# A change to a kernel

A Trainium2 kernel in raw Bass. Each change is traced through the code before it is run; then its result is given, and at the end why.

## The inputs

From the reference program:

~~~python
D_MODEL = 1024
BATCH = 1
SEQ = 1024
DEPTH = 1
DEC_BATCH = 1
DEC_SEQ = 64
PAST_LEN = 512
CHUNK = 64
D_A = 512
D_B = 512
CONV_A = 31
CONV_B = 3
D_FF = 2816
CONV_F = 3
D_IN = 2 * D_A + 3 * D_B + 2 * D_MODEL
RMS_EPS = 1e-6
LN_EPS = 1e-5
kernel_name = "gated_parallel_conv_streaming_encoder"
_drawn_inputs = setup_inputs
def setup_inputs(seed: int = 0) -> dict:
    key = jax.random.key(seed)
    ks = jax.random.split(key, 24)
    f32 = jnp.float32
    nrm = lambda k, shape, s: jax.random.normal(k, shape, f32) * s
    return {
        "x_prompt": nrm(ks[0], (BATCH, SEQ, D_MODEL), 1.0),
        "x_sample": nrm(ks[1], (DEC_BATCH, DEC_SEQ, D_MODEL), 1.0),
        "cache_conv_a": nrm(ks[2], (DEPTH, DEC_BATCH, CONV_A - 1, D_A), 0.5),
        "cache_conv_b": nrm(ks[3], (DEPTH, DEC_BATCH, CONV_B - 1, D_B), 0.5),
        "cache_ffn_conv": nrm(ks[4], (DEPTH, DEC_BATCH, CONV_F - 1, D_FF), 0.5),
        "norm1_g": 1.0 + nrm(ks[5], (DEPTH, D_MODEL), 0.02),
        "w_in": nrm(ks[6], (DEPTH, D_MODEL, D_IN), D_MODEL ** -0.5),
        "b_gate": nrm(ks[7], (DEPTH, 2 * D_MODEL), 0.02),
        "dw_a": nrm(ks[8], (DEPTH, CONV_A, D_A), CONV_A ** -0.5),
        "b_dw_a": nrm(ks[9], (DEPTH, D_A), 0.02),
        "ln_a_g": 1.0 + nrm(ks[10], (DEPTH, D_A), 0.02),
        "ln_a_b": nrm(ks[11], (DEPTH, D_A), 0.02),
        "w_a_out": nrm(ks[12], (DEPTH, D_A, D_MODEL), D_A ** -0.5),
        "dw_b": nrm(ks[13], (DEPTH, CONV_B, D_B), CONV_B ** -0.5),
        "w_b_out": nrm(ks[14], (DEPTH, D_B, D_MODEL), D_B ** -0.5),
        "w_o": nrm(ks[15], (DEPTH, D_MODEL, D_MODEL), D_MODEL ** -0.5),
        "norm2_g": 1.0 + nrm(ks[16], (DEPTH, D_MODEL), 0.02),
        "w_up": nrm(ks[17], (DEPTH, D_MODEL, 2 * D_FF), D_MODEL ** -0.5),
        "dw_f": nrm(ks[18], (DEPTH, CONV_F, D_FF), CONV_F ** -0.5),
        "w_down": nrm(ks[19], (DEPTH, D_FF, D_MODEL), D_FF ** -0.5),
        "final_g": 1.0 + nrm(ks[20], (D_MODEL,), 0.02),
    }
def setup_inputs(seed=0):
    import zlib
    import numpy as np
    out = dict(_drawn_inputs(seed))
    spreads = {}
    factors = {'b_gate': 8.0,
     'b_dw_a': 4.783,
     'ln_a_g': 7.39,
     'ln_a_b': 8.0,
     'norm2_g': 2.858,
     'final_g': 8.677,
     'cache_conv_b': 3.299}
    for name, (base, spread) in spreads.items():
        noise = np.random.default_rng([zlib.crc32(name.encode()), seed]).standard_normal(out[name].shape)
        drawn = base * np.exp(spread * noise) if base else spread * noise
        out[name] = __import__('jax').numpy.asarray(drawn.astype(out[name].dtype))
    for name, factor in factors.items():
        out[name] = (out[name] * factor).astype(out[name].dtype)
    return out
~~~

## The kernel

This version passes the check below. Parts that the changes do not touch are left out, as marked.

~~~python
from contextlib import ExitStack
import concourse.bass as bass
from concourse import mybir
F32 = mybir.dt.float32
F32R = mybir.dt.float32r
ALU = mybir.AluOpType
ACT = mybir.ActivationFunctionType
P = 128
CHUNKS = 3
def streaming_encoder(nc: bass.Bass, ins, outs):
    D = ins["x_prompt"].shape[2]
    NP = ins["x_prompt"].shape[1]
# ... lines 13 to 17 left out
    KD, KA, KB, KF = D // P, DA // P, DB // P, DF // P
# ... lines 19 to 23 left out
    CW = W // CHUNKS
# ... lines 25 to 30 left out
    NT = len(TILES)
    SW = NT * P
    T3 = NT // CHUNKS
    CUTS = [P0] + [P0 + T3 * P * c for c in range(1, CHUNKS)] + [W]
# ... lines 35 to 62 left out
    assert 2 * HN == W - P0 and HN % 4 == 0 and HN // 2 >= 256 and 2 * MW == D
# ... lines 64 to 80 left out
        pack_rows.append(sum(r for _, r in pack))
# ... lines 82 to 87 left out
    at = [-(-nc.sbuf_base // 64) * 64]
    def place(name, shape, dtype, offset=None):
        size = 4
        for s in shape[1:]:
            size *= s
        if offset is None:
            offset = at[0]
            at[0] += -(-size // 64) * 64
            assert at[0] <= nc.sbuf_usable_end
        return nc.alloc_sbuf_tensor_at(name, shape, dtype, offset=offset), offset
    h_hi, h_at = place("h_hi", [P, KD, W], F32R)
# ... lines 99 to 108 stand in the diff
    res, _ = place("res", [P, KD * W], F32)
    w_raw, w_raw_at = place("w_raw", [P, 2, KD * P], F32)
    w_hi, _ = place("w_hi", [P, 2, KD * P], F32R)
# ... lines 112 to 118 stand in the diff
    XHAT = 4
    assert XHAT * D <= U_AT
    out_rows, _ = place("out_rows", [P, NT, D], F32, h_at)
    cv = res[:, 0:KA * CVW].rearrange("p (c n) -> p c n", c=KA)
    EA = KA * CVW
    EB = EA + CVW
    EC = EB + SW
    bw_in, v_row, e_b, e_c = res[:, EA:EA + W], res[:, EB:EB + W], res[:, EB:EB + SW], res[:, EC:EC + SW]
    assert EC + SW <= KD * W and SW >= CVW
    packs = res[:, 0:4 * P].rearrange("p (k n) -> p k n", k=4)
    g1_row = res[:, EB:EB + D]
# ... lines 130 to 136 stand in the diff
        size = 4
        for n in shape[1:]:
            size *= n
        offset = here[0]
        if over is None:
            here[0] += -(-size // 32) * 32
            assert here[0] <= nc.sbuf_usable_end
        else:
            offset = over
        return nc.alloc_sbuf_tensor_at(name, shape, dtype, offset=offset), offset
    qk, qk_at = stack("qk", [P, 2, W], F32)
    qk_lo, _ = stack("qk_lo", [P, 2, W], F32R, qk_at)
    qt, qt_at = stack("qt", [P, 3, HN], F32)
    qt_lo, _ = stack("qt_lo", [P, 3, HN], F32R, qt_at)
    qb_hi, qb_at = stack("qb_hi", [P, 7, HN], F32R)
    sum7, _ = stack("sum7", [P, MH, HN], F32)
    wk, wk_at = stack("wk", [P, 4, MW], F32)
    wk_lo, _ = stack("wk_lo", [P, 4, MW], F32R, wk_at)
    ws, ws_at = stack("ws", [P, 3, MW], F32)
    ws_lo, _ = stack("ws_lo", [P, 3, MW], F32R, ws_at)
    wb_hi, wb_at = stack("wb_hi", [P, 7, MW], F32R)
    assert here[0] <= mid_at + 4 * KD * W
    wf_lo, _ = stack("wf_lo", [P, 2, KD * P], F32R, w_raw_at)
    here[0] = w_lo_at
    tf0, _ = stack("tf0", [P, W], F32)
    tf1, _ = stack("tf1", [P, W], F32)
    rb2_t, _ = stack("rb2", [P, W], F32)
    sum1, _ = stack("sum1", [P, MH, HN], F32)
    sum6, _ = stack("sum6", [P, MH, HN], F32)
    qf_hi, _ = stack("qf_hi", [P, 2, W], F32R, qk_at)
    qf_lo, _ = stack("qf_lo", [P, 2, W], F32R, qb_at)
    ac_t, _ = stack("ac", [P, W], F32, qt_at)
    wd_hi, _ = stack("wd_hi", [P, 2, D], F32R, wb_at)
    gf_t, _ = stack("gf_row", [P, D], F32, ws_at)
    sq_out, _ = stack("sq_out", [P, D], F32, h_at + 4 * NT * D)
    rb2, sl, ac, gf_row = rb2_t[:, :], tf1[:, :], ac_t[:, :], gf_t[:, :]
    wd_raw = wk[:, :, :].rearrange("p b c -> p (b c)")
# ... lines 174 to 179 stand in the diff
        return ap[:, first:first + count * step].rearrange("p (r c) -> p r c", c=step)[:, :, bass.ds(k, 1)]
    def col(name, k):
        return cols[:, bass.ds(C[name] + k, 1)]
    with ExitStack() as ctx:
        XYS = ctx.enter_context(nc.psum_tensor("XYS", [P, 2 * CHUNKS + 2, 512], F32))
        X, Y, S = XYS[:, 0:CHUNKS, :], XYS[:, CHUNKS:2 * CHUNKS, :], XYS[:, 2 * CHUNKS:, :]
        S_flat = S[:, :, :].rearrange("p b n -> p (b n)")
        def sem(name):
            return ctx.enter_context(nc.semaphore(name))
        x_in = [sem(f"x_in{s}") for s in range(3)]
        xr_in = [sem(f"xr_in{s}") for s in range(2)]
        params_in, g1_in, gf_in = sem("params_in"), sem("g1_in"), sem("gf_in")
        w_in = [sem("w_in0"), sem("w_in1")]
        wd_in = sem("wd_in")
        stored = sem("stored")
        x_out, y_out, s_out = sem("x_out"), sem("y_out"), sem("s_out")
        unit_done, down_done, s_full, xt_done = sem("unit_done"), sem("down_done"), sem("s_full"), sem("xt_done")
        whi_done, wlo_done = sem("whi_done"), sem("wlo_done")
        wdhi_done, wdlo_done, ws_done = sem("wdhi_done"), sem("wdlo_done"), sem("ws_done")
        qt_done, qbhi_done, qblo_done = sem("qt_done"), sem("qbhi_done"), sem("qblo_done")
        sums_zero, down_added, block_done = sem("sums_zero"), sem("down_added"), sem("block_done")
        hhi_done, hlo_done = sem("hhi_done"), sem("hlo_done")
        qhi_done, qlo_done = sem("qhi_done"), sem("qlo_done")
        const_done, mean_done, rs_done, pads_done = sem("const_done"), sem("mean_done"), sem("rs_done"), sem("pads_done")
        warm = sem("warm")
# ... lines 205 to 211 stand in the diff
        def last_wo(c):
            return (wo_part, c + 1) if c < CHUNKS - 1 else (unit_done, N_F)
        def last_wo_added(c):
            return (added_part, c + 1) if c < CHUNKS - 1 else (y_out, Y_F0)
        TURN_AT, TILE_AT = [0, 2 * CHUNKS], [CHUNKS - 1, CHUNKS + 1]
        def rows3(ap):
            return ap.rearrange("p (c n) -> p c n", c=CHUNKS)
        def bank(b):
            return b[:, :, 0:CW]
        B_STEPS = 8
        F_STEPS = 9
        def input_banks(t, rows):
            b = Y[:, 1:3, :] if t % 2 else S[:, :, :]
# ... lines 225 to 238 left out
        GB = GA + D
        block = ctx.enter_context(nc.Block())
        @block.sync
        def _(sp):
# ... lines 243 to 256 left out
            sp.dma_start(g1_row, ins["norm1_g"][0:1, :].to_broadcast([P, D])).then_inc(g1_in, 16)
# ... lines 258 to 314 left out
            sp.dma_start(gf_row, ins["final_g"].rearrange("(a d) -> a d", a=1).to_broadcast([P, D])).then_inc(gf_in, 16)
            n_out = 0
            sp.wait_ge(s_out, S_STATE + 1)
            for s, group in enumerate(("p", "s")):
                sp.dma_start(outs[f"new_conv_a_{group}"].rearrange("l b r (c p) -> (l b r c) p", p=P),
                             state_rows[0:HA * KA, s, :]).then_inc(stored, 16)
                sp.dma_start(outs[f"new_conv_b_{group}"].rearrange("l b r (c p) -> (l b r c) p", p=P),
                             state_rows[s * H * KB:(s + 1) * H * KB, 2, :]).then_inc(stored, 16)
            sp.wait_ge(s_out, S_FST + 1)
            for s, group in enumerate(("p", "s")):
                sp.dma_start(outs[f"new_ffn_conv_{group}"].rearrange("l b r (c p) -> (l b r c) p", p=P),
                             state_rows[s * H * KF:(s + 1) * H * KF, 3, :]).then_inc(stored, 16)
            for t, (g, r, rows, _) in enumerate(TILES):
                sp.wait_ge(y_done, t + 1)
                sp.dma_start(y_rows[g][r:r + rows, :], out_rows[0:rows, t, :]).then_inc(stored, 16)
            sp.wait_ge(stored, 16 * (6 + NT))
        @block.gpsimd
        def _(pool):
            pool.memset(ident[:, :], 0.0).then_inc(const_done, 1)
            pool.wait_ge(const_done, 1)
            pool.affine_select(out=ident[:, :], in_=ident[:, :], compare_op=ALU.not_equal, fill=1.0, base=0,
                               pattern=[[-1, P]], channel_multiplier=1).then_inc(const_done, 1)
            pool.memset(half, -0.5).then_inc(const_done, 1)
            pool.memset(ones[:, :], 1.0).then_inc(const_done, 1)
            for part in (h_hi, h_lo):
                pool.memset(part[:, :, 0:P0].bitcast(F32), 0.0).then_inc(const_done, 1)
            for part in (q_hi, q_lo):
                pool.memset(part[:, :, 0:P0].bitcast(F32), 0.0).then_inc(const_done, 1)
            pool.memset(u_in[:, :, 0:HA - P0], 0.0).then_inc(const_done, 1)
            def rms_of_rows(t, rows, base):
                pool.wait_ge(ss_done, base + t + 1)
                pool.tensor_scalar(ms[0:rows, t:t + 1], ss[0:rows, t:t + 1], 1.0 / D, RMS_EPS,
                                   ALU.mult, ALU.add).then_inc(mean_done, 1)
                pool.wait_ge(mean_done, base + t + 1)
                pool.tensor_tensor(rs[0:rows, t:t + 1], ms[0:rows, t:t + 1], half[0:rows, 0:1],
                                   ALU.pow).then_inc(rs_done, 1)
            for t, (_, _, rows, _) in enumerate(TILES):
                rms_of_rows(t, rows, 0)
            pool.wait_ge(b_step, B_STEPS * KB)
            pool.memset(e_b[:, CVW:SW], 0.0).then_inc(pads_done, 1)
            pool.wait_ge(s_out, S_VAR + 1)
            pool.tensor_tensor(r9, m9, half, ALU.pow).then_inc(rs_done, 1)
            pool.wait_ge(qlo_done, KB + 2 * KA)
            pool.memset(stream[:, :, 0:P0], 0.0).then_inc(pads_done, 1)
            pool.wait_ge(s_full, S_XT + NT - SKIP)
            pool.memset(sq2, 0.0).then_inc(stat_step, 1)
            pool.wait_ge(s_out, S_MS + 1)
            pool.tensor_tensor(r9, m9, half, ALU.pow).then_inc(rs_done, 1)
# ... lines 363 to 367 left out
            for t, (_, _, rows, _) in enumerate(TILES):
                pool.wait_ge(ss_done, NT + t + 1)
                pool.tensor_scalar(ms[0:rows, t:t + 1], ss[0:rows, t:t + 1], 1.0 / D, RMS_EPS,
                                   ALU.mult, ALU.add).then_inc(mean_done, 1)
                pool.wait_ge(mean_done, NT + t + 1)
                pool.tensor_tensor(rs[0:rows, t:t + 1], ms[0:rows, t:t + 1], half[0:rows, 0:1],
                                   ALU.pow).then_inc(rs_done, 1)
        @block.tensor
        def _(pe):
            def products(dst, w_at, a, cols, k, first, last):
                hi, lo = a
                for p, (w, act) in enumerate(((w_at[0], hi), (w_at[0], lo), (w_at[1], hi))):
                    done = pe.matmul(dst, w, act[:, k, cols[0]:cols[1]], start=(first and p == 0), stop=(last and p == 2))
                return done
# ... lines 382 to 385 left out
            def chunk(b, c, slot, k_tiles, hi, lo, before=None, cuts=None, pads=False, w_low=w_lo):
# ... lines 387 to 390 left out
                for k in range(k_tiles):
                    if before:
                        before(k)
                    last = products(b[:, c, start:start + cols[1] - cols[0]], unit_weights(slot, k, w_low), (hi, lo),
                                    cols, k, k == 0, k == k_tiles - 1)
                return last
            def unit(n0, per, i, free, uses, k_tiles, hi, lo, hooks=(), before=None, part=None, cuts=None, w_low=w_lo,
# ... lines 398 to 402 left out
                for c in order:
                    last = chunk(b, c, slot, k_tiles, hi, lo, before and before(c), cuts, w_low=w_low)
                    if c == order[-1]:
                        last.then_inc(unit_done, 1)
                    elif part:
                        last.then_inc(part, 1)
                    if c < len(hooks) and hooks[c]:
                        hooks[c]()
            def turn_params():
                pe.wait_ge(params_in, 16 * sum(len(p) for p in PACKS))
                pe.wait_ge(s_out, S_COLS)
                for k, rows in enumerate(pack_rows):
                    last = pe.transpose(S[:, 0, pack_at[k]:pack_at[k] + rows], packs[0:rows, k, :],
                                        ident[0:rows, 0:rows])
                last.then_inc(s_full, 1)
            def turn_input(t):
                rows = TILES[t][2]
                pe.wait_ge(xhat_done, t + 1)
                b, first_bank, free = (Y, 1, y_out) if t % 2 else (S, 0, s_out)
                if t >= 2:
                    pe.wait_ge(free, t // 2)
                for k in range(KD):
                    last = pe.transpose(b[:, first_bank + k // 4, (k % 4) * P:(k % 4) * P + rows],
                                        mid[0:rows, (t % XHAT) * D + k * P:(t % XHAT) * D + (k + 1) * P],
                                        ident[0:rows, 0:rows])
                last.then_inc(xt_done, 1)
# ... lines 429 to 442 left out
            pe.wait_ge(const_done, 9)
# ... lines 444 to 459 left out
                unit(N_B + 1, 6, b, y_out, Y_B + 3 * b, KD, h_hi, h_lo)
                unit(N_B + 2, 6, b, x_out, X_B + 1 + 3 * b, KD, h_hi, h_lo)
                unit(N_B + 3, 6, b, y_out, Y_B + 1 + 3 * b, KD, h_hi, h_lo)
                unit(N_B + 4, 6, b, x_out, X_B + 2 + 3 * b, KD, h_hi, h_lo)
                unit(N_B + 5, 6, b, y_out, Y_B + 2 + 3 * b, KD, h_hi, h_lo)
            def row_of(src, part):
                def run():
                    if part == 0:
                        for c in range(2):
                            last = pe.matmul(S[:, c, :], ones[:, :], src[:, c * 512:(c + 1) * 512], start=True, stop=True)
                    else:
# ... lines 471 to 476 stand in the diff
                        pe.wait_ge(ln_step, 3)
                        pe.wait_ge(pads_done, 1)
                    pe.wait_ge(s_out, S_MEAN + part)
                    row_of(e_b, part)()
                return run
            def sum_columns(src):
                for t in range(NT):
                    last = pe.matmul(S[:, 0, t:t + 1], src[:, t * P:(t + 1) * P], ones[:, 0:1], start=True, stop=True)
                last.then_inc(s_full, 1)
            def ln_columns():
                pe.wait_ge(ln_step, 10)
                pe.wait_ge(s_out, S_VAR)
                sum_columns(e_b)
# ... lines 490 to 498 stand in the diff
                unit(n0 + 1, 4, i, y_out, yb + 2 * i, KD, h_hi, h_lo, hooks[1])
                pe.wait_ge(qlo_done, q_need)
                unit(n0 + 2, 4, i, x_out, xb + 1 + 2 * i, KB, q_hi, q_lo, hooks[2])
                unit(n0 + 3, 4, i, y_out, yb + 1 + 2 * i, KB, q_hi, q_lo, hooks[3])
            with pe.Fori(0, KD // 2 - 1) as i:
                mix_pair(N_P1, X_P1, Y_P1, i, KB)
            mix_pair(N_P1, X_P1, Y_P1, KD // 2 - 1, KB,
                     ((None, None, mean_row(0)), (mean_row(1),), (None, None, ln_columns), (None, ln_row(0), ln_row(1))))
            def turn_residual(t, use, loads, s):
                rows = TILES[t][2] if isinstance(t, int) else P
                pe.wait_ge(xr_in[s], 16 * loads)
                pe.wait_ge(s_out, use)
                for k in range(KD):
                    last = pe.transpose(S[:, k // 4, (k % 4) * P:(k % 4) * P + rows],
                                        xr[0:rows, s * D + k * P:s * D + (k + 1) * P], ident[0:rows, 0:rows])
                last.then_inc(s_full, 1)
# ... lines 515 to 520 left out
            for k in range(KD):
                pe.wait_ge(hlo_done, k + 1)
                for c in range(CHUNKS):
                    last = products(X[:, c, third(c)[0] - c * CW:CW], unit_weights(0, k), (h_hi, h_lo), third(c), k,
                                    k == 0, k == KD - 1)
            last.then_inc(unit_done, 1)
# ... lines 527 to 533 left out
            unit(N_WO + 1, 2, i, y_out, Y_WO + i, KD, h_hi, h_lo, part=wo_part)
            pe.wait_ge(state_done, 2)
            pe.wait_ge(b_step, B_STEPS * KB)
            pe.wait_ge(s_out, S_STATE)
            for s in range(2):
                pe.transpose(S[0:HA * KA, 0, s * P:(s + 1) * P], state[:, s * HA * KA:(s + 1) * HA * KA], ident[:, :])
            pe.transpose(S[0:2 * H * KB, 0, 2 * P:3 * P], state[:, ST_B:ST_F], ident[:, :]).then_inc(s_full, 1)
            def ffn_in(c):
                return lambda k: pe.wait_ge(hlo_done, KD + KD * c + k + 1)
            def rms_columns():
                pe.wait_ge(stat_step, 1 + KD)
                pe.wait_ge(s_out, S_MS)
                sum_columns(sq2)
# ... lines 547 to 555 stand in the diff
                 before=lambda c: (lambda k: rms_row(1)() if k == 3 else None) if c == 1 else None)
            unit(N_F + 2, 0, 0, x_out, X_F0 + 1, KD, h_hi, h_lo, w_low=wf_lo)
            unit(N_F + 3, 0, 0, y_out, Y_F0 + 1, KD, h_hi, h_lo, w_low=wf_lo)
            def down_weights(k, m):
                return wd_hi[:, k, m * P:(m + 1) * P], wk_lo[:, 2 * k + m // MH, m % MH * P:(m % MH + 1) * P]
            W_AT = {M1: (wk_lo, 0, 0), M7: (wk_lo, 1, 1), M2: (wk_lo, 2, 2), M4: (wk_lo, 3, 3),
                    M5: (ws_lo, 0, 4), M6: (ws_lo, 1, 5), M3: (ws_lo, 2, 6)}
            Q_AT = {M1: (qk_lo, 0, P0, 0), M7: (qk_lo, 0, P0 + HN, 1), M2: (qk_lo, 1, P0, 2), M3: (qk_lo, 1, P0 + HN, 3),
                    M5: (qt_lo, 0, 0, 4), M6: (qt_lo, 1, 0, 5), M4: (qt_lo, 2, 0, 6)}
            def block_product(idx, m, j):
                w_low, w_k, w_h = W_AT[j]
                q_low, q_k, q_0, q_h = Q_AT[j]
                rows = slice(m * P, (m + 1) * P)
                for c in range(2):
# ... lines 570 to 573 left out
                    last = pe.matmul(dst, w_low[:, w_k, rows], qb_hi[:, q_h, a:b], start=False, stop=True)
                last.then_inc(down_done, 1)
# ... lines 576 to 597 left out
            ffn_units(G - 1, part=value_part, cuts=CUTS)
            pe.wait_ge(f_step, F_STEPS * (KF - 1) + 1)
            pe.wait_ge(s_out, S_FST)
            pe.transpose(S[0:2 * H * KF, 0, 0:P], state[:, ST_F:], ident[:, :]).then_inc(s_full, 1)
            def turn_stream(t):
# ... lines 603 to 610 left out
                for k in range(KD):
                    last = pe.transpose(XYS[0:rows, TURN_AT[t % 2] + k // 4, (k % 4) * P:(k % 4 + 1) * P],
                                        stream[:, k, c0:c0 + rows], ident[:, :])
                last.then_inc(xt_done, 1)
            pe.wait_ge(wdlo_done, 2 * (G - 1) + 1)
            pe.wait_ge(qlo_done, Q_F + 1)
            for t, (_, _, rows, c0) in enumerate(TILES):
# ... lines 618 to 623 left out
                for c in range(2):
                    out = XYS[0:rows, TILE_AT[t % 2] + c, :]
                    for k in range(2):
# ... lines 627 to 630 left out
                        last = pe.matmul(out, q_high, w_low, start=False, stop=k == 1)
                    last.then_inc(down_done, 1)
        @block.scalar
        def _(act):
            act.wait_ge(const_done, 3)
            act.activation(state_rows[:, 0, 0:NT], half, ACT.Square).then_inc(warm, 1)
            def split_hi(n0, per=0, i=0, k_tiles=KD, first=False):
                s = n0 % 2
                act.wait_ge(w_in[s], 16 * (n0 // 2 + 1) + 16 * (per // 2) * i)
                if not first:
                    act.wait_ge(unit_done, n0 - 1 + per * i)
                act.activation(w_hi[:, s, 0:k_tiles * P], w_raw[:, s, 0:k_tiles * P], ACT.Copy).then_inc(whi_done, 1)
            def square_rows(t):
                rows = TILES[t][2]
                act.wait_ge(x_in[t % 3], 16 * (t // 3 + 1))
                if t:
                    act.wait_ge(ss_done, t)
                act.activation(t1[0:rows, 0:D], x_slot[t % 3][0:rows, :], ACT.Square,
                               accum_out=ss[0:rows, t:t + 1]).then_inc(ss_done, 1)
            def input_hi(t):
                _, _, rows, c0 = TILES[t]
                act.wait_ge(xt_done, t + 1)
                act.activation(h_hi[:, :, c0:c0 + rows], input_banks(t, rows), ACT.Copy).then_inc(hhi_done, 1)
            square_rows(0)
            square_rows(1)
            input_hi(0)
            square_rows(2)
            split_hi(0, first=True)
            input_hi(1)
            square_rows(3)
            input_hi(2)
            square_rows(4)
            split_hi(1, first=True)
            square_rows(5)
            input_hi(3)
            for t in range(4, NT):
                if t + 2 < NT:
                    square_rows(t + 2)
                input_hi(t)
            act.wait_ge(s_full, 1)
            act.activation(cols[:, :], S[:, 0, 0:NC], ACT.Copy).then_inc(s_out, 1)
# ... lines 672 to 680 left out
            for s, c0 in enumerate((HA + NP - HA, UW - HA)):
                act.activation(state[:, s * HA * KA:(s + 1) * HA * KA].rearrange("p (r c) -> p c r", c=KA),
                               u_in[:, :, c0:c0 + HA], ACT.Copy).then_inc(state_done, 1)
            with act.Fori(0, KB // 2) as b:
                for u in range(2):
# ... lines 686 to 690 left out
                    act.activation(rows3(t0[:, :]), bank(bk), ACT.Copy).then_inc(out, 1)
# ... lines 692 to 695 left out
                    act.activation(q_hi[:, bass.ds(2 * b + u, 1), P0:W], t1[:, P0:W].rearrange("p (a n) -> p a n", a=1),
                                   ACT.Copy).then_inc(qhi_done, 1)
# ... lines 698 to 716 left out
            def copy_row(dst, n, part, scale=1.0, width=CVW):
                act.wait_ge(s_full, n + 1 + part - SKIP)
                lo, hi = (0, 1024) if part == 0 else (1024, width)
                act.activation(dst[:, lo:hi], S_flat[:, 0:hi - lo], ACT.Copy, scale=scale).then_inc(s_out, 1)
# ... lines 721 to 725 left out
            for c in range(KA):
                act.wait_ge(ln_step, 3 + c + 1)
                if c >= 2:
                    act.wait_ge(ln_step, 3 + KA + c - 1)
# ... lines 730 to 738 left out
            for c in range(KA):
                act.wait_ge(ln_step, 11 + c + 1)
                act.activation(cv[:, c, :], cv[:, c, :], ACT.Silu, scale=col("ln_a_g", c),
                               bias=col("ln_a_b", c)).then_inc(silu_done, 1)
            for c in range(KA):
                act.wait_ge(silu_done, c + 1)
                for a, b, n in ((0, P0, NP), (CS, S0, NS)):
                    act.activation(q_hi[:, c, b:b + n], cv[:, c, a:a + n], ACT.Copy).then_inc(qhi_done, 1)
# ... lines 747 to 751 left out
            def load_x(t, s, turned_before):
                act.wait_ge(s_full, turned_before)
                act.dma_start(xr[:, s * D:(s + 1) * D], x_rows[0][bass.ds(t * P, P), :]).then_inc(xr_in[s], 16)
            def residual(t, c0, rows, use):
                act.wait_ge(s_full, use + 1 - SKIP)
                act.wait_ge(qlo_done, KB + 2 * KA)
                act.activation(stream[:, :, bass.ds(c0, rows)],
                               S[:, :, :].rearrange("p b (k n) -> p (b k) n", n=P)[:, :, 0:rows],
                               ACT.Copy).then_inc(s_out, 1)
            def merged_hi(k):
                act.wait_ge(prod_done, k + 1)
                act.activation(h_hi[:, k, :], merged[:, k, :], ACT.Copy).then_inc(hhi_done, 1)
            def merge_pair(i, last=False):
# ... lines 765 to 767 left out
                if last:
                    for k in range(KD - 2):
                        merged_hi(k)
                for u in range(2):
                    split_hi(N_P2 + 4 + u, 4, i)
                    residual(2 * i + u, P0 + (2 * i + u) * P, P, S_XT + 2 * i + u)
                    if last:
# ... lines 775 to 777 left out
            merge_pair(KD // 2 - 1, last=True)
            act.wait_ge(s_full, S_XT - SKIP + NT - 1)
            act.dma_start(xr[0:NS, 0:D], x_rows[1][0:NS, :]).then_inc(xr_in[0], 16)
# ... lines 781 to 790 left out
            for c in range(CHUNKS):
                act.wait_ge(*last_wo(c))
                for k in range(KD):
                    if k == KD - 1:
                        act.wait_ge(*last_wo_added(c))
                    act.activation(h_hi[:, k, c * CW:(c + 1) * CW], stream[:, k, c * CW:(c + 1) * CW], ACT.Copy,
# ... lines 797 to 799 left out
            act.wait_ge(s_full, S_STATE + 1 - SKIP)
            act.activation(state_rows[0:HA * KA, 0:2, :].rearrange("p a n -> p (a n)"), S[0:HA * KA, 0, 0:2 * P],
                           ACT.Copy).then_inc(state_done, 1)
            act.activation(state_rows[0:2 * H * KB, 2, :], S[0:2 * H * KB, 0, 2 * P:3 * P], ACT.Copy).then_inc(s_out, 1)
            def silu(f):
                act.wait_ge(f_step, F_STEPS * f + F_STEPS - 1)
                act.activation(sl, tf1[:, :], ACT.Silu).then_inc(silu_done, 1)
            def ffn_hi(use):
                act.wait_ge(y_out, use)
                act.activation(qf_hi[:, 0, :], ac, ACT.Copy).then_inc(qhi_done, 1)
            def split_down():
                act.wait_ge(wd_in, 16 * G)
                act.wait_ge(down_done, ND * (G - 1))
                act.activation(wd_hi[:, :, :].rearrange("p k c -> p (k c)"), wd_raw, ACT.Copy).then_inc(wdhi_done, 1)
            def down_blocks_hi(g):
                act.wait_ge(ws_done, 4 * g + 4)
                act.activation(wb_hi[:, 0:4, :], wk[:, :, :], ACT.Copy).then_inc(wdhi_done, 1)
                act.activation(wb_hi[:, 4:7, :], ws[:, :, :], ACT.Copy).then_inc(wdhi_done, 1)
            def value_hi(g, u, use):
                act.wait_ge(y_out, use)
                if u == 0:
                    act.activation(qb_hi[:, 0, :], qk[:, 0, P0:P0 + HN], ACT.Copy).then_inc(qbhi_done, 1)
                    act.wait_ge(qt_done, 4 * g + 1)
                    act.activation(qb_hi[:, 4, :], qt[:, 0, :], ACT.Copy).then_inc(qbhi_done, 1)
                else:
                    act.activation(qb_hi[:, 2:4, :].rearrange("p b n -> p (b n)"), qk[:, 1, P0:W],
                                   ACT.Copy).then_inc(qbhi_done, 1)
                    act.wait_ge(qt_done, 4 * g + 2)
                    act.activation(qb_hi[:, 1, :], qk[:, 0, P0 + HN:W], ACT.Copy).then_inc(qbhi_done, 1)
                    act.wait_ge(qt_done, 4 * g + 4)
                    act.activation(qb_hi[:, 5:7, :], qt[:, 1:3, :], ACT.Copy).then_inc(qbhi_done, 1)
# ... lines 831 to 860 left out
            for c in range(CHUNKS):
                act.wait_ge(ac_part, c + 1)
                act.activation(qf_hi[:, 1, CUTS[c]:CUTS[c + 1]], ac[:, CUTS[c]:CUTS[c + 1]], ACT.Copy).then_inc(qhi_part, 1)
            act.wait_ge(s_full, S_FST + 1 - SKIP)
            act.activation(state_rows[0:2 * H * KF, 3, :], S[0:2 * H * KF, 0, 0:P], ACT.Copy).then_inc(s_out, 1)
            def stream_rows(t):
                act.wait_ge(xt_done, NT + t + 1)
                act.activation(out_rows[0:TILES[t][2], t, :], pair(TURN_AT[t % 2], t), ACT.Copy).then_inc(rows_done, 1)
# ... lines 869 to 880 left out
        def _(dve):
            def sub(out, full, hi, done):
                dve.tensor_tensor(out, full, hi.bitcast(F32), ALU.subtract).then_inc(done, 1)
            def split_lo(n0, per=0, i=0, k_tiles=KD, lo=w_lo):
                s, n = n0 % 2, k_tiles * P
                dve.wait_ge(whi_done, n0 + 1 + per * i)
                sub(lo[:, s, 0:n], w_raw[:, s, 0:n], w_hi[:, s, 0:n], wlo_done)
            def normalise(t):
                rows = TILES[t][2]
                dve.wait_ge(rs_done, t + 1)
                if t >= XHAT:
                    dve.wait_ge(xt_done, t - XHAT + 1)
                dve.scalar_tensor_tensor(mid[0:rows, (t % XHAT) * D:(t % XHAT + 1) * D], x_slot[t % 3][0:rows, :],
                                         rs[0:rows, t:t + 1], g1_row[0:rows, :], ALU.mult,
                                         ALU.mult).then_inc(xhat_done, 1)
            def input_lo(t):
                _, _, rows, c0 = TILES[t]
                dve.wait_ge(hhi_done, t + 1)
                sub(h_lo[:, :, c0:c0 + rows], input_banks(t, rows), h_hi[:, :, c0:c0 + rows], y_out if t % 2 else s_out)
# ... lines 900 to 914 left out
            dve.wait_ge(const_done, 9)
# ... lines 916 to 920 left out
            def first_tap(c):
                dve.wait_ge(hist_done, 2)
                dve.tensor_scalar(res[:, bass.ds(c * CVW, CVW)], mid[:, bass.ds(U_AT + c * UW, CVW)],
                                  col("dw_a", c), col("b_dw_a", c), ALU.mult, ALU.add).then_inc(tap_done, 1)
            def tap(c, k):
                dve.wait_ge(tap_done, c * TAPS_A + k)
                dst = res[:, bass.ds(c * CVW, CVW)]
                dve.scalar_tensor_tensor(dst, mid[:, bass.ds(U_AT + c * UW + k, CVW)], col("dw_a", k * KA + c), dst,
                                         ALU.mult, ALU.add).then_inc(tap_done, 1)
            def glu(j):
# ... lines 931 to 935 left out
                dve.tensor_tensor(mid[:, bass.ds(base, cut)].rearrange("p (c n) -> p c n", c=CHUNKS - 1),
                                  Y[:, 0:CHUNKS - 1, 0:CW],
                                  t0[:, 0:cut].rearrange("p (c n) -> p c n", c=CHUNKS - 1), ALU.mult).then_inc(u_part, 1)
                dve.tensor_tensor(mid[:, bass.ds(base + cut, end)], Y[:, CHUNKS - 1, 0:end], t0[:, cut:cut + end],
                                  ALU.mult).then_inc(u_part, 1)
                dve.tensor_tensor(mid[:, bass.ds(U_AT + j * UW + US, NS)], Y[:, CHUNKS - 1, CW - NS:CW], t0[:, S0:W],
                                  ALU.mult).then_inc(y_out, 1)
# ... lines 943 to 956 left out
            def mixer_b(b, u, taps):
# ... lines 958 to 966 left out
                dve.tensor_tensor(rows3(bw_in), bank(val), rows3(t0[:, :]), ALU.mult).then_inc(val_out, 1)
# ... lines 968 to 973 left out
                def conv(a, b, done):
                    out = v_row[:, a:b]
                    dve.tensor_scalar(out, bw_in[:, a - H:b - H], col("dw_b", c), None, ALU.mult).then_inc(b_step, 1)
                    for k in range(1, TAPS_B):
                        dve.wait_ge(b_step, done + k)
                        dve.scalar_tensor_tensor(out, bw_in[:, a - H + k:b - H + k], col("dw_b", k * KB + c), out,
                                                 ALU.mult, ALU.add).then_inc(b_step, 1)
# ... lines 981 to 990 left out
                dve.tensor_tensor(rows3(t1[:, :]), bank(gate), rows3(v_row), ALU.mult).then_inc(gate_out, 1)
                taps(3 * u + 2)
                dve.wait_ge(qhi_done, c + 1)
                sub(q_lo[:, bass.ds(c, 1), P0:W], t1[:, P0:W].rearrange("p (a n) -> p a n", a=1),
# ... lines 995 to 997 left out
            with dve.Fori(0, KB // 2) as b:
                first_tap(b + 1)
                def taps(place):
                    for k in range(1 + per6 * place, 1 + per6 * (place + 1)):
# ... lines 1002 to 1004 left out
            def merge_b(u, i, n):
# ... lines 1006 to 1008 left out
                dve.tensor_tensor(mid[:, bass.ds((2 * i + u) * W, W)].rearrange("p (c n) -> p c n", c=CHUNKS),
                                  bank(bk), rows3((t0, t1)[u][:, :]), ALU.mult).then_inc(out, 1)
# ... lines 1011 to 1022 left out
            dve.tensor_tensor(e_b[:, 0:CVW], cv[:, 0, :], cv[:, 1, :], ALU.add).then_inc(ln_step, 1)
            for c in range(2, KA):
                dve.wait_ge(ln_step, c - 1)
                dve.tensor_tensor(e_b[:, 0:CVW], e_b[:, 0:CVW], cv[:, c, :], ALU.add).then_inc(ln_step, 1)
            split_lo(N_P1 + 2, 4, i, k_tiles=KB)
            dve.wait_ge(s_out, S_MEAN + 2)
            for c in range(KA):
                dve.tensor_tensor(cv[:, c, :], cv[:, c, :], e_c[:, 0:CVW], ALU.subtract).then_inc(ln_step, 1)
            dve.wait_ge(sq_done, 2)
            dve.tensor_tensor(e_b[:, 0:CVW], sq[0], sq[1], ALU.add).then_inc(ln_step, 1)
            for c in range(2, KA):
                dve.wait_ge(sq_done, c + 1)
                dve.wait_ge(ln_step, 3 + KA + c - 1)
                dve.tensor_tensor(e_b[:, 0:CVW], e_b[:, 0:CVW], sq[c % 2], ALU.add).then_inc(ln_step, 1)
            split_lo(N_P1 + 3, 4, i, k_tiles=KB)
# ... lines 1038 to 1053 stand in the diff
            for c in range(KA):
                dve.tensor_tensor(cv[:, c, :], cv[:, c, :], e_c[:, 0:CVW], ALU.mult).then_inc(ln_step, 1)
            for c in range(KA):
                for u, (a, b, n) in enumerate(((0, P0, NP), (CS, S0, NS))):
                    dve.wait_ge(qhi_done, KB + 2 * c + u + 1)
                    sub(q_lo[:, c, b:b + n], cv[:, c, a:a + n], q_hi[:, c, b:b + n], qlo_done)
            def merge_a(u, i):
                bk, out = ((X, x_out), (Y, y_out))[u]
                t = (t0, t1)[u]
                dve.wait_ge(out, (X_P2, Y_P2)[u] + 1 + 2 * i)
                dve.wait_ge(unit_done, N_P2 + 3 + u + 4 * i)
                dve.tensor_tensor(rows3(t[:, :]), bank(bk), rows3(t[:, :]), ALU.mult).then_inc(out, 1)
# ... lines 1066 to 1068 left out
            def merged_lo(k):
                dve.wait_ge(hhi_done, NT + k + 1)
                sub(h_lo[:, k, :], merged[:, k, :], h_hi[:, k, :], hlo_done)
# ... lines 1072 to 1088 left out
            dve.wait_ge(pads_done, 2)
# ... lines 1090 to 1095 left out
            def add_squares(i, u):
                dve.wait_ge(sq_done, KA + 1 + u + 2 * i)
                dve.wait_ge(stat_step, 1 + u + 2 * i)
                dve.tensor_tensor(sq2[:, 0:W], sq2[:, 0:W], (t0, t1)[u][:, :], ALU.add).then_inc(stat_step, 1)
# ... lines 1100 to 1106 left out
            add_residual(i, 0)
            add_squares(i, 0)
            for c in range(CHUNKS):
                part = slice(c * CW, (c + 1) * CW)
                dve.wait_ge(*last_wo(c))
                dve.tensor_tensor(stream[:, KD - 1, part], Y[:, c, 0:CW], stream[:, KD - 1, part],
                                  ALU.add).then_inc(last_wo_added(c)[0], 1)
                for k in range(KD):
                    dve.wait_ge(hhi_done, NT + KD + c * KD + k + 1)
                    dve.scalar_tensor_tensor(h_lo[:, k, part], stream[:, k, part], col("norm2_g", k),
                                             h_hi[:, k, part].bitcast(F32), ALU.mult, ALU.subtract).then_inc(hlo_done, 1)
# ... lines 1118 to 1124 stand in the diff
            def keep_state(f, use):
                dve.wait_ge(x_out, use + 1)
                for s, c0 in enumerate((P0 + NP - H, W - H)):
                    st = dve.tensor_copy(every(state, ST_F + s * H * KF, H, KF, f),
                                         tf0[:, c0:c0 + H].rearrange("p (r a) -> p r a", a=1))
                st.then_inc(f_step, 1)
            def conv_tap(f, k, a, b):
                out, src = tf1[:, a:b], tf0[:, a - H + k:b - H + k]
                if k == 0:
                    dve.tensor_scalar(out, src, col("dw_f", f), None, ALU.mult).then_inc(f_step, 1)
                else:
                    dve.scalar_tensor_tensor(out, src, col("dw_f", k * KF + f), out,
                                             ALU.mult, ALU.add).then_inc(f_step, 1)
            def conv(f, k):
                if k:
                    dve.wait_ge(f_step, F_STEPS * f + 1 + k)
# ... lines 1141 to 1143 left out
                dve.wait_ge(f_step, F_STEPS * f + 1 + TAPS_F)
                dve.tensor_copy(tf0[:, S0 - H:S0].rearrange("p (r a) -> p r a", a=1),
                                every(cols, C["cache_ffn_conv"], H, KF, f)).then_inc(f_step, 1)
                for small in range(TAPS_F):
                    dve.wait_ge(f_step, F_STEPS * f + 2 + TAPS_F + small)
                    conv_tap(f, small, S0, S0 + H)
            def scale_silu(f):
                dve.wait_ge(silu_done, KA + 1 + f)
                dve.tensor_tensor(sl, sl, rb2, ALU.mult).then_inc(f_step, 1)
            def value(f, n, dst):
                dve.wait_ge(f_step, F_STEPS * f + F_STEPS)
                dve.wait_ge(unit_done, n + 1)
                dve.tensor_tensor(rows3(dst), bank(Y), rows3(sl), ALU.mult).then_inc(y_out, 1)
            def ffn_lo():
                dve.wait_ge(qhi_done, Q_F + 1)
                sub(qf_lo[:, 0, :], ac, qf_hi[:, 0, :], qlo_done)
            def split_down():
                dve.wait_ge(wdhi_done, 2 * (G - 1) + 1)
                sub(wk_lo[:, :, :].rearrange("p b c -> p (b c)"), wd_raw,
# ... lines 1163 to 1175 left out
            def down_blocks_lo(g):
                dve.wait_ge(wdhi_done, 2 * g + 1)
                sub(wk_lo[:, :, :], wk[:, :, :], wb_hi[:, 0:4, :], wdlo_done)
                dve.wait_ge(wdhi_done, 2 * g + 2)
                sub(ws_lo[:, :, :], ws[:, :, :], wb_hi[:, 4:7, :], wdlo_done)
# ... lines 1181 to 1183 left out
            def first_sum_lo(g):
                dve.wait_ge(qbhi_done, 5 * g + 2)
                sub(qt_lo[:, 0, :], T1, qb_hi[:, 4, :], qblo_done)
# ... lines 1187 to 1193 left out
            def values_lo(g):
                dve.wait_ge(qbhi_done, 5 * g + 4)
                dve.wait_ge(qt_done, 4 * g + 4)
                sub(qk_lo[:, 1, P0:W], qk[:, 1, P0:W], qb_hi[:, 2:4, :].rearrange("p b n -> p (b n)"), qblo_done)
                sub(qk_lo[:, 0, P0:W], qk[:, 0, P0:W], qb_hi[:, 0:2, :].rearrange("p b n -> p (b n)"), qblo_done)
                dve.wait_ge(qbhi_done, 5 * g + 5)
                sub(qt_lo[:, 1:3, :], qt[:, 1:3, :], qb_hi[:, 5:7, :], qblo_done)
# ... lines 1201 to 1212 left out
            def ffn_group(i, first=False, last=False):
# ... lines 1214 to 1222 left out
                if last:
# ... lines 1224 to 1226 left out
                value(2 * i, N_F + 1 + 4 * i, ac if last else qk[:, 0, :])
                if last:
# ... lines 1229 to 1247 left out
                if not last:
                    split_lo(N_F + 4, 4, i, lo=wf_lo)
                scale_silu(2 * i + 1)
                if not last:
# ... lines 1252 to 1264 left out
            ffn_group(G - 1, last=True)
            dve.wait_ge(f_step, F_STEPS * KF)
            for c in range(CHUNKS):
                part = slice(CUTS[c], CUTS[c + 1])
                dve.wait_ge(*((value_part, c + 1) if c < CHUNKS - 1 else (unit_done, N_F + 4 * G)))
                dve.tensor_tensor(ac[:, part], Y[:, c, 0:CUT_LEN[c]], sl[:, part], ALU.mult).then_inc(ac_part, 1)
                dve.wait_ge(qhi_part, c + 1)
                sub(qf_lo[:, 1, part], ac[:, part], qf_hi[:, 1, part], qlo_part)
# ... lines 1273 to 1279 left out
            def final_norm(t):
                rows = TILES[t][2]
                dve.wait_ge(rs_done, NT + 2 + t + 1)
                x = out_rows[0:rows, t, :]
                dve.scalar_tensor_tensor(x, x, rs[0:rows, t:t + 1], gf_row[0:rows, :], ALU.mult,
                                         ALU.mult).then_inc(y_done, 1)
# ... lines 1286 to 1300 left out
def kernel(**inputs):
# ... lines 1302 to 1314 left out
    ins = {n: nc.dram_tensor(f"in_{n}", arrays[f"in_{n}"].shape, F32, kind="ExternalInput").ap() for n in _INS}
# ... lines 1316 to 1319 left out
~~~

## The check

Each version is built for the chip and then run in the instruction-level simulator with its race detector on. The run must end, and the outputs must be finite and agree with the reference within bounds. A version can fail by a data race, a semaphore race, a deadlock, NaN or inf, wrong values, a read of memory that it has not written, or a refusal by the build. The simulator fills memory that was never written with NaN and refuses most reads of bytes that still belong to an earlier tile.

## Change 1, to the kernel above

~~~diff
--- before.py
+++ after.py
@@ -99,10 +99,12 @@
     h_lo, _ = place("h_lo", [P, KD, W], F32R)
     cols, _ = place("cols", [P, NC], F32)
     ident, _ = place("ident", [P, P], F32)
-    ones, _ = place("ones", [P, P], F32)
+    ones_r, ones_at = place("ones_r", [P, P], F32R)
+    ones = nc.alloc_sbuf_tensor_at("ones", [P, P], F32, offset=ones_at)
     state, _ = place("state", [P, 2 * H * (KB + KF) + 2 * HA * KA], F32)
     state_rows, _ = place("state_rows", [P, 4, P], F32)
-    stats, _ = place("stats", [P, 64], F32)
+    stats, stats_at = place("stats", [P, 64], F32)
+    stats_r = nc.alloc_sbuf_tensor_at("stats_r", [P, 64], F32R, offset=stats_at)
     q_hi, q_at = place("q_hi", [P, KA, W], F32R)
     q_lo, _ = place("q_lo", [P, KA, W], F32R)
     mid, mid_at = place("mid", [P, KD * W], F32)
@@ -112,7 +114,8 @@
     w_lo, w_lo_at = place("w_lo", [P, 2, KD * P], F32R)
     t0, _ = place("t0", [P, W], F32)
     t1, _ = place("t1", [P, W], F32)
-    xr, _ = place("xr", [P, 3 * D], F32)
+    xr, xr_at = place("xr", [P, 3 * D], F32)
+    xr_r = nc.alloc_sbuf_tensor_at("xr_r", [P, 3 * D], F32R, offset=xr_at)
     U_AT = KD * W - KA * UW
     u_in = mid[:, U_AT:].rearrange("p (c n) -> p c n", c=KA)
     merged = mid[:, :].rearrange("p (c n) -> p c n", c=KD)
@@ -130,7 +133,7 @@
     stream = res[:, :].rearrange("p (c n) -> p c n", c=KD)
     x_slot = [xr[:, s * D:(s + 1) * D] for s in range(3)]
     sq = [xr[:, 0:CVW], xr[:, SW:SW + CVW]]
-    diag = xr[:, SW:2 * SW]
+    diag_hi, diag_lo = xr_r[:, SW:2 * SW], xr_r[:, 0:SW]
     sq2 = xr[:, 0:SW]
     here = [q_at]
     def stack(name, shape, dtype, over=None):
@@ -174,6 +177,7 @@
     ss, ms, rs = stats[:, 0:NT], stats[:, NT:2 * NT], stats[:, 2 * NT:3 * NT]
     m9, r9 = stats[:, 3 * NT:4 * NT], stats[:, 4 * NT:5 * NT]
     half = stats[:, 5 * NT:6 * NT]
+    r9_hi = stats_r[:, 6 * NT:7 * NT]
     ST_B = 2 * HA * KA
     ST_F = ST_B + 2 * H * KB
     def every(ap, first, count, step, k):
@@ -205,7 +209,7 @@
         ss_done, sq_done, silu_done, state_done = sem("ss_done"), sem("sq_done"), sem("silu_done"), sem("state_done")
         xhat_done, hist_done, u_part, tap_done = sem("xhat_done"), sem("hist_done"), sem("u_part"), sem("tap_done")
         b_step, ln_step, prod_done, stat_step = sem("b_step"), sem("ln_step"), sem("prod_done"), sem("stat_step")
-        f_step, y_done = sem("f_step"), sem("y_done")
+        f_step, y_done, diag_step = sem("f_step"), sem("y_done"), sem("diag_step")
         wo_part, added_part = sem("wo_part"), sem("added_part")
         value_part, ac_part, qhi_part, qlo_part = sem("value_part"), sem("ac_part"), sem("qhi_part"), sem("qlo_part")
         last_added, rows_done = sem("last_added"), sem("rows_done")
@@ -471,6 +475,12 @@
                         last = pe.matmul(S[:, 0, 0:SW - 1024], ones[:, :], src[:, 1024:SW], start=True, stop=True)
                     last.then_inc(s_full, 1)
                 return run
+            def row_of_diagonals(part):
+                for c in range(2) if part == 0 else (2,):
+                    n = min(512, SW - c * 512)
+                    pe.matmul(S[:, c % 2, 0:n], ones_r[:, :], diag_hi[:, c * 512:c * 512 + n], start=True, stop=False)
+                    last = pe.matmul(S[:, c % 2, 0:n], ones_r[:, :], diag_lo[:, c * 512:c * 512 + n], start=False, stop=True)
+                last.then_inc(s_full, 1)
             def mean_row(part):
                 def run():
                     if part == 0:
@@ -490,9 +500,10 @@
             def ln_row(part):
                 def run():
                     if part == 0:
+                        pe.wait_ge(diag_step, 3)
                         pe.wait_ge(ln_step, 11)
                     pe.wait_ge(s_out, S_LNR + part)
-                    row_of(diag, part)()
+                    row_of_diagonals(part)
                 return run
             def mix_pair(n0, xb, yb, i, q_need, hooks=((), (), (), ())):
                 unit(n0, 4, i, x_out, xb + 2 * i, KD, h_hi, h_lo, hooks[0])
@@ -547,9 +558,10 @@
             def rms_row(part):
                 def run():
                     if part == 0:
+                        pe.wait_ge(diag_step, 6)
                         pe.wait_ge(stat_step, KD + 2)
                     pe.wait_ge(s_out, S_R2 + part)
-                    row_of(diag, part)()
+                    row_of_diagonals(part)
                 return run
             unit(N_F, 0, 0, x_out, X_F0, KD, h_hi, h_lo, (None, None, rms_columns), before=ffn_in, w_low=wf_lo)
             unit(N_F + 1, 0, 0, y_out, Y_F0, KD, h_hi, h_lo, (rms_row(0),), w_low=wf_lo,
@@ -1038,16 +1050,23 @@
             def moments(use, n, eps):
                 dve.wait_ge(s_full, use + 1 - SKIP)
                 dve.tensor_scalar(m9, S[:, 0, 0:NT], 1.0 / n, eps, ALU.mult, ALU.add).then_inc(s_out, 1)
-            def diagonals(done, count):
+            def diagonals(done, count, steps):
+                def spread(out, column, signal):
+                    dve.tensor_tensor(out.rearrange("p (t n) -> p t n", t=NT),
+                                      ident[:, :].rearrange("p (a n) -> p a n", a=1).to_broadcast([P, NT, P]),
+                                      column.rearrange("p (t a) -> p t a", a=1).to_broadcast([P, NT, P]),
+                                      ALU.mult).then_inc(signal, 1)
                 dve.wait_ge(rs_done, count)
-                dve.tensor_tensor(diag.rearrange("p (t n) -> p t n", t=NT),
-                                  ident[:, :].rearrange("p (a n) -> p a n", a=1).to_broadcast([P, NT, P]),
-                                  r9.rearrange("p (t a) -> p t a", a=1).to_broadcast([P, NT, P]),
-                                  ALU.mult).then_inc(done, 1)
+                dve.tensor_copy(r9_hi, r9).then_inc(diag_step, 1)
+                dve.wait_ge(diag_step, steps + 1)
+                sub(m9, r9, r9_hi, diag_step)
+                spread(diag_hi, r9_hi.bitcast(F32), diag_step)
+                dve.wait_ge(diag_step, steps + 2)
+                spread(diag_lo, m9, done)
             moments(S_VAR, DA, LN_EPS)
             split_lo(N_P1 + 4, 4, i)
             merge_b(0, i, N_P1 + 2 + 4 * i)
-            diagonals(ln_step, NT + 1)
+            diagonals(ln_step, NT + 1, 0)
             split_lo(N_P1 + 5, 4, i)
             merge_b(1, i, N_P1 + 3 + 4 * i)
             dve.wait_ge(s_out, S_LNR + 2)
@@ -1118,7 +1137,7 @@
             split_lo(N_WO + 3, 2, i, lo=wf_lo)
             add_squares(i, 1)
             moments(S_MS, D, RMS_EPS)
-            diagonals(stat_step, NT + 2)
+            diagonals(stat_step, NT + 2, 3)
             def gate(f, n):
                 dve.wait_ge(unit_done, n + 1)
                 dve.tensor_tensor(rows3(tf0[:, :]), bank(X), rows3(rb2), ALU.mult).then_inc(x_out, 1)
~~~

### Trace

1. The diff, hunk by hunk.
 - `ones` becomes an F32 alias at `ones_at` of a placed F32R tensor `ones_r`. `stats_r` is an F32R alias of `stats`.
 - `xr_r` is an F32R alias of `xr`.
 - `diag` (xr columns SW:2*SW) is replaced by `diag_hi` (the same columns) and `diag_lo` (columns 0:SW), both F32R.
 - `r9_hi` is `stats_r[:, 6*NT:7*NT]`.
 - There is one new semaphore, `diag_step`.
 - `row_of_diagonals(part)` is new PE code on S banks 0 and 1.
 - `ln_row` and `rms_row` gain waits on `diag_step` 3 and 6 and call the new function.
 - `diagonals` becomes copy, subtract, spread, spread. Its calls pass steps 0 and 3.

2. Sizes. SEQ 1024 gives eight tiles and the 64 sample rows give a ninth, so NT = 9, SW = 1152 and D = 1024. `xr` has 3072 columns and 2*SW = 2304, so both halves fit. `r9_hi` takes columns 54:63 of 64 and `half` takes 45:54, so they do not meet. The aliases add no bytes.

3. Overlapping allocation. Does a second tensor at the same offset build? `stack("qk_lo", ..., qk_at)` over `qk` goes through the same `alloc_sbuf_tensor_at`, and the base passes with it. The returned value is used only with slices, and the resulting APs have `rearrange` and `bitcast`, which the base applies to such slices too.

4. Who writes `ones_r`? Only `pool.memset(ones[:, :], 1.0)` does, as F32, on the same bytes. PE waits `const_done` 9: memset, affine_select, half, ones, two h pads, two q pads and the u_in pad make 9, so ones is complete. Is an F32R matmul operand with an F32 writer acceptable? The pads of `h_hi` are written by `pool.memset(part[:, :, 0:P0].bitcast(F32), 0.0)`, and the merged-stage products feed F32R matmuls from column 0 on if `third(0)` begins there, but that definition is left out. The value 1.0 needs no mantissa bits, so rounding cannot alter it. A builder rule that demands an F32R producer remains a residual risk; the Trainium skill does not state one.

5. The first `diagonals(ln_step, NT + 1, 0)`. `rs_done` >= 10 means nine row tiles plus the pool's pow into r9. The copy writes r9_hi (`diag_step` 1). The wait for 1 precedes `sub(m9, r9, r9_hi, diag_step)`, which reads r9_hi through the bitcast in `sub` and gives 2. `spread(diag_hi, ...)` reads r9_hi, already covered by the wait for 1, and gives 3. The wait for 2 then precedes `spread(diag_lo, m9, done)`, which increments `ln_step`. The Vector skill page warns that a same-engine read-after-write needs a semaphore; both new ones have it.

6. Can the wait for 2 be met by copy plus spread instead of copy plus sub? Both increments come from the Vector queue, and the Trainium skill's tensor engine page describes DVE as strict FIFO, with one drain per op on the Vector page. The base relies on the same pattern: four subtracts increment `ln_step` in a row while ACT waits `3 + c + 1` for each. The suspicion closes.

7. m9 is now overwritten. Its earlier reader is the pool pow. Moments write m9 and increment s_out; pool waits `S_VAR + 1`, reads m9 and increments `rs_done`; DVE waits on that. The write by `sub` is therefore after both. The next write of m9, `moments(S_MS, ...)`, follows a wait on a later `s_full`, which PE raises after it waited `ln_step` 11, the increment of the spread that reads m9. It is ordered.

8. `ln_step` count: 3 for the sum (c = 1, 2, 3), 4 subtracts, 3 square adds, total 10, and the last spread makes 11. PE waits `diag_step` 3 and then `ln_step` 11, covering both halves. The following ACT silu waits of 11 + c + 1 still match, since the new steps went to another semaphore.

9. `diag_lo` lies over `sq[0]`, `diag_hi` over `sq[1]`. The last reader of `sq[0]` is the add at c = 2, and `sq[1]` is read at c = 3. PE waits `ln_step` 10 before `sum_columns(e_b)`, whose `s_full` is awaited in `moments`, before any spread. Writes by ACT into `sq` are covered by `sq_done`. The new overlap is ordered.

10. Is slot 0 of `xr` reloaded while PE reads `diag_lo`? Formerly columns 0:1024 were idle here, so this is the important question. The first loads at this stage are issued by `act.dma_start(xr[:, s * D:...])` in `load_x`, defined after the silu code. On the ACT queue, silu waits `ln_step` 12, raised by DVE after `wait_ge(s_out, S_LNR + 2)`; that count comes from ACT's copies after the `s_full` of each row, which PE raises on its last matmul. All reads of `diag_lo` are then done. The call sites of the first loads are partly left out, but a call must stand after the definition. The printed sync lines hold no load of `xr` at this stage; the rest of that block is left out.

11. The second use. `sq2` is xr columns 0:1152, exactly under `diag_lo`. Pool memset makes `stat_step` 1, and eight add_squares make 9 = `1 + KD`. PE waits 9, reads sq2 in `sum_columns(sq2)` and raises `s_full`; `moments(S_MS, ...)` waits for it. So sq2 is dead before `diag_lo` is written. Pool's memset itself waits `S_XT + NT - SKIP`, after every residual transpose. `diag_step` runs copy 4, sub 5, spread 6; the waits are 3 + 1 = 4 and 3 + 2 = 5, and PE waits 6. `stat_step` becomes 10 = `KD + 2`.

12. Second-round write-after-read: r9_hi and both diag halves are rewritten after the LN rows were evacuated (`S_LNR + 2` awaited by DVE itself). `rs_done` >= NT + 2 covers the second pow.

13. PE rows. Part 0: c = 0 and 1, n = 512, banks S0 and S1, columns 0:512 and 512:1024. Part 1: c = 2, n = min(512, 128) = 128, bank S0, columns 1024:1152. Each bank gets a start=True matmul, then start=False over the same columns, adjacent in the PE stream, so no second group clears the bits in between. A 512-column fp32 output fills exactly one bank. One `s_full` increment per part, as in `row_of`. The waits `S_LNR + part` and `S_R2 + part` are kept, so bank 0 is evacuated before part 1.

14. Coverage and values. Each spread writes NT*P = 1152 columns on 128 partitions, all that PE reads. Each column holds one nonzero, so the column sum is hi + lo, with hi already rounded by the copy and only lo rounded again. That is close to fp32. eps keeps r9 finite. `diag_hi` of an already rounded value times 1 or 0 stays exact. Both matmul operands are F32R, as in `products`. DVE inputs all start at partition 0 in SBUF.

15. Forecast. Every new read has a writer and a wait. The riskiest new access is PE's read of `diag_lo` in xr columns 0:1152, closed against `sq2` by `moments`' `s_full` wait and against reloads by the `S_LNR + 2` wait before silu. What remains is a builder rule on the F32-written `ones_r` and unseen lines. The version is expected to pass.

Verdict before the run: it passes the check (chance of passing: 86 in 100).

### Result

The version read memory that it had not written, or went out of bounds.

~~~text
RuntimeError: Attempt to read data for sbuf tensor ones_r_53 (id: 10) accessed memory that's potentially conflicting with
  - ones_54 (line 103, 
~~~

## Trying a fix

The message says that a read made through `ones_r` (id 10) met bytes that conflict with `ones_54`, the second tensor placed over it. The change makes two tensor handles at `ones_at`: `pool.memset(ones[:, :], 1.0)` writes through `ones`, so the bytes belong to that handle, while `row_of_diagonals` passes `ones_r[:, :]` to `pe.matmul`. Nothing ever writes through `ones_r`. Waiting for `const_done` 9 orders the write but does not change its owner. Step 4 of the trace treated equal bytes as enough. The repair has to give both dtypes one owner: a bitcast view of `ones_r`, as the pads of `h_hi` have. Placing separate memory would also need another write. The other new aliases do not share the slip: `diag_hi`, `diag_lo` and `r9_hi` are each written and read through their F32R tensor, and `m9` through `stats`.

~~~diff
--- before.py
+++ after.py
@@ -100,6 +100,6 @@
     cols, _ = place("cols", [P, NC], F32)
     ident, _ = place("ident", [P, P], F32)
-    ones_r, ones_at = place("ones_r", [P, P], F32R)
-    ones = nc.alloc_sbuf_tensor_at("ones", [P, P], F32, offset=ones_at)
+    ones_r, _ = place("ones_r", [P, P], F32R)
+    ones = ones_r[:, :].bitcast(F32)
     state, _ = place("state", [P, 2 * H * (KB + KF) + 2 * HA * KA], F32)
     state_rows, _ = place("state_rows", [P, 4, P], F32)
~~~

The memset, the F32 row and column sums and the new F32R products now all use the one tensor `ones_r`, so the refused read has its own writer. Slices of the view are plain access patterns; no space, semaphore or count moves. The printed `h_hi` pads set the precedent for an F32 memset under an F32R operand. What remains is a fault that the refusal hid, chiefly an early load of `xr` slot 0 in a left-out line, racing with `diag_lo`. A pass is more likely. Chance of passing: 82 in 100.

The patched version passed the check.

The run confirms that one owner for the bytes of `ones_r` removes the refusal, and that no second fault shows; the version was not run on a chip. The patch only quiets the check: address, memset, `const_done` count and products stay the same. It gives up no overlap and no part of the change. The forecast's early load of `xr` slot 0 was a guess at left-out lines, and no race was reported.

## Why change 1 failed

The deciding rule, taken from the check's text and the message, is that written bytes count for the tensor that wrote them; an equal address does not transfer them. Before the change the matmuls read `ones` under the name that the memset wrote, and that protected these lines.

On a chip the address is the same, and `pe.wait_ge(const_done, 9)` orders the memset before the read, so only the checker objects to the two names (not run).

The trace in hindsight. Step 4 asked "Who writes `ones_r`?", found only the F32 memset "on the same bytes", and then turned to rounding and a producer rule. Its comparison with `h_hi` did not fit: `part[:, :, 0:P0].bitcast(F32)` is a view of the same tensor, whereas `ones` was a second allocation. The patched version makes the comparison fit.

Step 3 had cited `qk_lo` over `qk`, but only to show that such a pair builds. There `sub(qk_lo[:, 1, P0:W], ...)` writes under the name that PE later reads, and that protects the passing kernel. Placing the pair beside `ones_r` would have shown the difference.

Step 15's "Every new read has a writer and a wait" repeats the error of step 4. It named a builder rule on the F32-written `ones_r` and unseen lines as the remaining risk. The patched version keeps that F32 memset, now through a view, and passes, so the builder rule was not the obstacle.

To carry over. When a change adds a second allocation at an existing SBUF offset to get another dtype, check that, for every read under the new name, the last write of those bytes before it was made under that same name; a `.bitcast` view of one tensor is a different case from a second tensor.
